# A change to a kernel

A Trainium2 kernel in raw Bass. Each change is traced through the code before it is run; then its result is given, and at the end why.

## The inputs

From the reference program:

~~~python
D_MODEL = 1024
BATCH = 1
SEQ = 2048
DEPTH = 1
CHUNK = 64
Q_BLOCK = 128
EPS = 1e-6
MLA_HEADS = 8
MLA_NOPE = 64
MLA_ROPE = 32
MLA_V = 64
MLA_QK = MLA_NOPE + MLA_ROPE
Q_LORA = 768
KV_LORA = 256
ROPE_THETA = 10000.0
MLA_WIDTH = MLA_HEADS * MLA_V
HG_HEADS = 8
HG_DK = 64
HG_DV = 64
HG_KEY_WIDTH = HG_HEADS * HG_DK
HG_WIDTH = HG_HEADS * HG_DV
HG_BLOCK = 32
N_BRANCH = 2
IN_SPLITS = (Q_LORA, KV_LORA, MLA_ROPE, MLA_WIDTH,
             HG_KEY_WIDTH, HG_KEY_WIDTH, HG_WIDTH, HG_WIDTH,
             N_BRANCH * D_MODEL)
D_IN = sum(IN_SPLITS)
kernel_name = "hybrid_mla_hgrn2_gated_merge"
_drawn_inputs = setup_inputs
def setup_inputs(seed: int = 0) -> dict:
    key = jax.random.key(seed)
    ks = jax.random.split(key, 14)
    def nrm(k, shape, fan_in):
        return jax.random.normal(k, shape, jnp.float32) * (fan_in ** -0.5)
    def gain(k, shape):
        return 1.0 + 0.02 * jax.random.normal(k, shape, jnp.float32)
    return {
        "x": jax.random.normal(ks[0], (BATCH, SEQ, D_MODEL), jnp.float32),
        "g_pre": gain(ks[1], (DEPTH, D_MODEL)),
        "w_in": nrm(ks[2], (DEPTH, D_MODEL, D_IN), D_MODEL),
        "b_gate": 0.01 * jax.random.normal(ks[3], (DEPTH, N_BRANCH * D_MODEL), jnp.float32),
        "g_q": gain(ks[4], (DEPTH, Q_LORA)),
        "w_uq": nrm(ks[5], (DEPTH, Q_LORA, MLA_HEADS * MLA_QK), Q_LORA),
        "g_kv": gain(ks[6], (DEPTH, KV_LORA)),
        "w_ukv": nrm(ks[7], (DEPTH, KV_LORA, MLA_HEADS * (MLA_NOPE + MLA_V)), KV_LORA),
        "lb_logits": 0.1 * jax.random.normal(ks[8], (DEPTH + 1, HG_KEY_WIDTH), jnp.float32),
        "g_hgrn": gain(ks[9], (DEPTH, HG_DV)),
        "w_branch_a": nrm(ks[10], (DEPTH, MLA_WIDTH, D_MODEL), MLA_WIDTH),
        "w_branch_b": nrm(ks[11], (DEPTH, HG_WIDTH, D_MODEL), HG_WIDTH),
        "w_out": nrm(ks[12], (DEPTH, D_MODEL, D_MODEL), D_MODEL),
        "g_post": gain(ks[13], (DEPTH, D_MODEL)),
    }
def setup_inputs(seed=0):
    import zlib
    import numpy as np
    out = dict(_drawn_inputs(seed))
    spreads = {}
    factors = {'b_gate': 8.0, 'g_q': 8.0, 'g_kv': 8.0, 'g_hgrn': 3.768, 'g_post': 3.88}
    for name, (base, spread) in spreads.items():
        noise = np.random.default_rng([zlib.crc32(name.encode()), seed]).standard_normal(out[name].shape)
        drawn = base * np.exp(spread * noise) if base else spread * noise
        out[name] = __import__('jax').numpy.asarray(drawn.astype(out[name].dtype))
    for name, factor in factors.items():
        out[name] = (out[name] * factor).astype(out[name].dtype)
    return out
~~~

## The kernel

This version passes the check below. Parts that the changes do not touch are left out, as marked.

~~~python
import numpy as np
import concourse.bass as bass
from concourse import mybir
from contextlib import ExitStack
from collections import namedtuple
F32 = mybir.dt.float32
F32R = mybir.dt.float32r
ALU = mybir.AluOpType
ACT = mybir.ActivationFunctionType
AX = mybir.AxisListType
ds = bass.ds
P = 128
S = 2048
D = 1024
KD = D // P
TT = S // P
BLK = 512
NB = S // BLK
TPB = BLK // P
# ... lines 20 to 43 left out
N_LORA = KQ + KKV
# ... lines 45 to 55 left out
def three_products(pe, out, a, b, first, last):
    (a_hi, a_lo), (b_hi, b_lo) = a, b
    pe.matmul(out, a_hi, b_hi, start=first, stop=False)
# ... lines 59 to 64 left out
def input_projection(nc, hT_hi, hT_lo, shared, x, g_pre, w_in, b_gate, lb_logits, g_hgrn, ident_d, causal_d,
                     projT, gateTok, hgTok, rsRow, rsTok):
    sems = []
    with ExitStack() as ctx:
        def sb(name, shape, dt=F32):
            return ctx.enter_context(nc.sbuf_tensor(name, shape, dt))
        def sem(name):
            sems.append(nc.alloc_semaphore(name))
            return sems[-1]
        with nc.sbuf_tensor("x_even", [P, TPB, D], F32) as x_even, nc.sbuf_tensor("x_odd", [P, TPB, D], F32) as x_odd:
# ... lines 75 to 80 left out
        v_raw = [shared.v_raw0, sb("v_raw1", [P, D])]
# ... lines 82 to 84 left out
        gain = sb("gain", [P, KD])
# ... lines 86 to 88 left out
        rstd = sb("rstd", [P, TT])
# ... lines 90 to 94 left out
        bank = ctx.enter_context(nc.psum_tensor("bankA", [P, 8, BLK], F32))
        const_in = sem("const_in")
        const_set = sem("const_set")
        waited_pool = sem("waited_pool")
        x_in = [[sem(f"x_in{g}{j}") for j in range(TPB)] for g in range(2)]
# ... lines 100 to 112 left out
        stored = [sem(f"stored{i}") for i in range(4)]
# ... lines 114 to 147 left out
        with nc.Block() as block:
            @block.sync
            def _(sp):
                def load_next_constants():
# ... lines 152 to 157 left out
                    sp.dma_start(shared.gain[:], g_hgrn[0:1, :].to_broadcast([P, VD])).then_inc(next_const, 16)
# ... lines 159 to 165 left out
                for g in range(NB):
# ... lines 167 to 170 left out
                    for j in range(TPB):
                        t = g * TPB + j
                        sp.dma_start(x_tile[g % 2][:, j], x[t * P:(t + 1) * P, :]).then_inc(x_in[g % 2][j], 16)
                        if t == 1:
                            sp.dma_start(ident[:], ident_d).then_inc(const_in, 16)
                            sp.dma_start(gain[:], g_pre.rearrange("o (k p) -> p (o k)", p=P),
                                         allow_slow_non_contiguous=True).then_inc(const_in, 16)
# ... lines 178 to 191 left out
                def store_values(first, end):
                    for t in range(first, end):
# ... lines 194 to 204 left out
                for s in stored:
# ... lines 206 to 213 left out
            def _(pool):
# ... lines 215 to 217 left out
                pool.tensor_scalar(ones_r[:], ones[:], 1.0, None, ALU.mult).then_inc(const_set, 1)
                def split_tile(u, n, arrived):
# ... lines 220 to 222 left out
                    pool.tensor_scalar(w_hi[:, u], w_raw[:, u], 1.0, None, ALU.mult).then_inc(w_hi_ready, 1)
# ... lines 224 to 233 left out
                pool.tensor_scalar(w_hi[:, 0, :, 0:ROPE], w_raw[:, 0, :, 0:ROPE], 1.0, None, ALU.mult).then_inc(w_hi_ready, 1)
# ... lines 235 to 241 left out
                with pool.Fori(0, len(SEG_COLS)) as s:
                    for k in range(KD):
# ... lines 244 to 250 left out
                        pool.tensor_scalar(wt_hi[:, k], wt_raw[:, u], 1.0, None, ALU.mult).then_inc(wt_hi_ready, 1)
# ... lines 252 to 257 left out
                pool.tensor_scalar(shared.next_w[1], shared.next_w[0], 1.0, None, ALU.mult).then_inc(next_w_hi, 1)
# ... lines 259 to 263 left out
            def _(act):
# ... lines 265 to 267 left out
                def squares(g, j):
                    n = g * TPB + j
                    act.wait_ge(x_in[g % 2][j], g // 2 * 16 + 16)
                    act.activation(stage[:, 0:2].rearrange("p a n -> p (a n)"), x_tile[g % 2][:, j], ACT.Square,
                                   accum_out=ss[:, n:n + 1]).then_inc(sq_done, 1)
                    act.wait_ge(sq_done, n + 1)
                    act.activation(std[:, n:n + 1], ss[:, n:n + 1], ACT.Sqrt, bias=eps[:, 0:1], scale=1.0 / D)\
                       .then_inc(std_ready, 1)
                def round_half(g, half):
                    if g + half == 0:
                        act.wait_ge(const_in, 32)
                    act.wait_ge(xT_done, 2 * g + half + 1)
                    for k in range(half * KD // 2, (half + 1) * KD // 2):
                        act.activation(hT_hi[:, k, g * BLK:(g + 1) * BLK], bank[:, B_XT + k % 4], ACT.Copy,
                                       scale=gain[:, k:k + 1]).then_inc(hT_hi_ready, 1)
                for g in range(NB + 1):
                    for half in range(2):
                        if g == 1:
                            round_half(0, half)
                        if g < NB:
                            for j in range(half * TPB // 2, (half + 1) * TPB // 2):
                                squares(g, j)
                        if g > 1:
                            round_half(g - 1, half)
                def latent_square(n, blk, src):
# ... lines 293 to 300 left out
                    act.activation(dst, src, ACT.Square).then_inc(c_sq_ready, 1)
# ... lines 302 to 320 left out
                def tile_out(n, u, func, sums=False, rows=P):
                    for blk in range(NB):
                        act.wait_ge(fm_done, n * NB + (8 + blk + 1))
                        act.wait_ge(stored[blk], n * 16 + 16)
# ... lines 325 to 329 left out
                        act.dma_start(projT[ds(n, 1), 0:rows, blk * BLK:(blk + 1) * BLK].rearrange("o p n -> (o p) n"),
                                      stage[0:rows, blk]).then_inc(stored[blk], 16)
# ... lines 332 to 334 left out
                for s in stored:
# ... lines 336 to 358 left out
                with act.Fori(1, len(SEG_COLS)) as s:
                    for t in range(TT):
                        act.wait_ge(tm_done, s * TT + (TT + t + 1))
                        act.wait_ge(stored[t % 4], s * (TT // 4 * 16) + (N_TILES + t // 4 + 1 - TT // 4) * 16)
                        act.activation(stage[:, t % 4], bank[:, t % 8], ACT.Copy).then_inc(tm_free, 1)
                        act.wait_ge(tm_free, s * TT + (8 + t + 1))
                        act.dma_start(gateTok[ds(s - 1, 1), t].rearrange("o p n -> (o p) n"), stage[:, t % 4])\
                           .then_inc(stored[t % 4], 16)
                act.wait_ge(c_stored, 32)
                for s in stored:
                    act.wait_ge(s, 16 * (1 + N_TILES + (len(SEG_COLS) - 1) * TT // 4))
            @block.vector
            def _(dve):
                dve.wait_ge(const_in, 32)
                def normalise(g, j):
                    n = g * TPB + j
                    dve.wait_ge(std_ready, n + 2)
                    dve.reciprocal(rstd[:, n:n + 1], std[:, n:n + 1]).then_inc(rstd_ready, 1)
                    dve.wait_ge(rstd_ready, n + 1)
                    dve.tensor_scalar(x_tile[g % 2][:, j], x_tile[g % 2][:, j], rstd[:, n:n + 1], None, ALU.mult)\
                       .then_inc(xn_ready, 1)
                def lo_half(g, half):
                    for k in range(half * KD // 2, (half + 1) * KD // 2):
                        dve.wait_ge(hT_hi_ready, g * KD + (k + 1))
                        cols = slice(g * BLK, (g + 1) * BLK)
                        dve.scalar_tensor_tensor(hT_lo[:, k, cols], bank[:, B_XT + k % 4], gain[:, k:k + 1],
                                                 hT_hi[:, k, cols].bitcast(F32), ALU.mult, ALU.subtract).then_inc(hT_lo_ready, 1)
# ... lines 386 to 394 left out
                for n in SUMMED:
                    g = int(n < KQ)
                    for blk in range(NB):
# ... lines 398 to 401 left out
                        dve.tensor_tensor(c_squares[:, g, cols], c_squares[:, g, cols], c_square[:, m % 2], ALU.add)\
# ... lines 403 to 411 left out
                dve.tensor_scalar(c_rstd[:, TT:2 * TT], c_rstd[:, TT:2 * TT], -SCALE, None, ALU.mult).then_inc(c_rstd_step, 1)
# ... lines 413 to 418 left out
                dve.tensor_tensor(lb_tmp[:, 1], lb_in[:, 0], lb_in[:, 1], ALU.add).then_inc(lb_step, 1)
# ... lines 420 to 422 left out
                dve.tensor_tensor(lb, lb_in[:, 0], lb_tmp[:, 2], ALU.mult).then_inc(lb_step, 1)
                dve.wait_ge(lb_step, 5)
                dve.tensor_scalar(span, lb, -1.0, 1.0, ALU.mult, ALU.add).then_inc(lb_step, 1)
# ... lines 426 to 431 left out
            def _(pe):
                pe.wait_ge(const_in, 32)
# ... lines 434 to 469 left out
                def latent_sums(x):
# ... lines 471 to 475 left out
                    for t in range(TPB):
                        at, rows = 2 * (x * TPB + t), slice(t * P, (t + 1) * P)
                        pe.matmul(bank[:, B_NORM, at:at + 2], c_sum_hi[:, x % 2, rows], ones_r[:], start=True, stop=False, skip_group_check=True)
                        last = pe.matmul(bank[:, B_NORM, at:at + 2], c_sum_lo[:, x % 2, rows], ones_r[:], start=False, stop=True,
# ... lines 480 to 548 left out
class Shared:
    def __init__(self, nc, ctx):
        def sb(name, shape, dt=F32):
            return ctx.enter_context(nc.sbuf_tensor("shared_" + name, shape, dt))
# ... lines 553 to 557 left out
        self.gain = sb("gain", [P, VD])
# ... lines 559 to 568 left out
        self.v_raw0 = sb("v_raw0", [P, D])
# ... lines 570 to 574 left out
class Small:
    def __init__(self, nc, ctx):
        def sb(name, shape, dt=F32):
            return ctx.enter_context(nc.sbuf_tensor("small_" + name, shape, dt))
# ... lines 579 to 583 left out
        self.chunk_min = sb("chunk_min", [P, 2, NB])
        self.least = sb("least", [P, 2])
# ... lines 586 to 588 left out
def merge_logits_and_recurrence(nc, hT_hi, hT_lo, shared, w_in, projT, hgTok, oB, w_ukv, g_kv):
    UNITS = PAIRS * NB
    CPB = BLK // HG_BLOCK
# ... lines 592 to 595 left out
    with ExitStack() as ctx:
        def sb(name, shape, dt=F32):
            return ctx.enter_context(nc.sbuf_tensor("d_" + name, shape, dt))
        def sem(name):
            sems.append(nc.alloc_semaphore("d_" + name))
            return sems[-1]
# ... lines 602 to 623 left out
        ident, causal, bias, gain, lb, span = shared.ident, shared.causal, shared.bias, shared.gain, shared.lb, shared.span
        inside = sb("inside", [P, BLK], mybir.dt.bfloat16)
        eps = sb("eps", [P, 1])
        bank = ctx.enter_context(nc.psum_tensor("bankD", [P, 8, BLK], F32))
        B_SCORE, B_TURN, B_UPD = 2, (4, 7), 5
# ... lines 629 to 637 left out
        stored = [sem("stored0"), sem("stored1")]
# ... lines 639 to 690 left out
        with nc.Block() as block:
# ... lines 692 to 767 left out
            def _(act):
                act.preload_act_table_set("natural_log_exp_and_others")
                act.wait_ge(const_set, 7)
                def logits(n, j):
                    act.wait_ge(prod_done, n * NB + (4 + j + 1))
                    act.wait_ge(stored[j % 2], n * 32 + (j // 2 + 1) * 16)
# ... lines 774 to 776 left out
                    act.dma_start(projT[ds(n + T_ML, 1), :, j * BLK:(j + 1) * BLK].rearrange("o p n -> (o p) n"), stage[:, j % 2])\
                       .then_inc(stored[j % 2], 16)
                for s in stored:
# ... lines 780 to 851 left out
                for s in stored:
                    act.wait_ge(s, 16 + 16 * UNITS * NB // 2)
            @block.vector
            def _(dve):
# ... lines 856 to 864 left out
                def lower_bounded(pair, u, trips):
                    dve.wait_ge(qf_in[u], trips * 32 + 32)
                    dve.tensor_scalar(f_in2[:, u], f_in2[:, u], span[:, ds(pair, 1)], lb[:, ds(pair, 1)], ALU.mult, ALU.add)\
                       .then_inc(f_ready, 1)
                def accumulated(n, blk):
# ... lines 870 to 872 left out
                    dve.tensor_tensor_scan(cum[:], inside[:], e[:], 0.0 if blk == 0 else carry[:, 0:1], ALU.mult, ALU.add)\
                       .then_inc(cum_ready, 1)
                    dve.tensor_scalar(f_in2[:, blk % 2], f_in2[:, blk % 2], -1.0, 1.0, ALU.mult, ALU.add).then_inc(k_ready, 1)
# ... lines 876 to 884 left out
                def decayed_q(n, u):
                    dve.wait_ge(up_ready, n + 1)
                    dve.tensor_tensor(q_in2[:, u], q_in2[:, u], e[:], ALU.mult).then_inc(q_ready, 1)
                def decayed_k(n, u):
                    dve.wait_ge(k_ready, n + 1)
                    dve.wait_ge(down_ready, n + 1)
                    dve.tensor_tensor(e[:], f_in2[:, u], e[:], ALU.mult).then_inc(kd_ready, 1)
                def unit(pair, blk, n, more):
# ... lines 893 to 919 left out
                    dve.tensor_tensor_scan(flat, flat, decay[:].rearrange("p v c -> p (v c)"), 0.0, ALU.add, ALU.mult)\
# ... lines 921 to 930 left out
                    for hh in range(2):
                        dve.wait_ge(o_lo_ready, n * 2 + (hh + 1))
                        dve.tensor_tensor(o_sum[:, hh], bank[:, B_TURN[hh]].rearrange("p (t n) -> p t n", n=P)[:, :, 0:VD],
                                          o_lo[:, hh], ALU.add).then_inc(o_sum_ready, 1)
# ... lines 935 to 937 left out
                    dve.tensor_tensor(o_lo[:], o_sum[:], o_sum[:], ALU.mult).then_inc(sq_ready, 1)
                    dve.wait_ge(sq_ready, n + 1)
                    dve.reduce_sum(mean[:].rearrange("p (h t) -> p h t", h=2), o_lo[:], AX.X).then_inc(mean_ready, 1)
                    dve.wait_ge(rms_ready, n + 1)
                    dve.tensor_tensor(o_sum[:].rearrange("p h t n -> p (h t) n"), o_sum[:].rearrange("p h t n -> p (h t) n"),
                                      rms[:].unsqueeze(2).to_broadcast([P, 2 * TPB, VD]), ALU.mult).then_inc(normed, 1)
                    dve.wait_ge(normed, n + 1)
                    dve.wait_ge(o_stored, n * 16 + 16)
                    dve.tensor_tensor(o_out[:].rearrange("p t h n -> p h t n"), o_sum[:],
                                      gain[:].unsqueeze(1).unsqueeze(1).to_broadcast([P, 2, TPB, VD]), ALU.mult).then_inc(o_ready, 1)
# ... lines 948 to 959 left out
            def _(pe):
                def scores(n):
# ... lines 962 to 997 left out
                def from_states(n):
                    pe.wait_ge(s_lo, n + 1)
                    for c in range(CPB):
                        own = slice(c * HG_BLOCK, (c + 1) * HG_BLOCK)
                        for half in range(2):
                            for hh in range(2):
                                end = half == 1 and c == CPB - 1
                                last = pe.matmul(bank[:, B_SCORE + hh, own], s_hl[HALVES[hh], c].rearrange("p a n -> p (a n)"),
                                                 qd[HALVES[hh], half, own], start=False, stop=end, skip_group_check=True)
                                if end:
# ... lines 1008 to 1019 left out
                with pe.Fori(0, UNITS) as n:
                    for g in range(NB * KD):
# ... lines 1022 to 1024 left out
                        if g == AT_SCORES:
                            scores(n)
# ... lines 1027 to 1047 left out
def latent_projections(nc, small, shared, projT, rsRow, rsTok, g_q, w_uq, rope_d, ident_d, qnT, qpT, knT, kpT, vTok):
# ... lines 1049 to 1053 left out
    RING, OUTS, TURNED = 6, 4, 5
# ... lines 1055 to 1061 left out
    TILES = (tuple(range(KQ, N_LORA)), tuple(range(KQ)))
    N_WKV, N_WQ = 2 * KKV, 3 * KQ
    sems = []
    with ExitStack() as ctx:
        def sb(name, shape, dt=F32):
            return ctx.enter_context(nc.sbuf_tensor("b_" + name, shape, dt))
        def sem(name):
            sems.append(nc.alloc_semaphore("b_" + name))
            return sems[-1]
# ... lines 1071 to 1094 left out
        gain = sb("gain", [P, N_LORA])
        rstd = sb("rstd", [P, TT])
        bank = ctx.enter_context(nc.psum_tensor("bankB", [P, 8, BLK], F32))
        const_in = sem("const_in")
# ... lines 1099 to 1115 left out
        stored = [sem(f"stored{i}") for i in range(OUTS)]
# ... lines 1117 to 1135 left out
        def gain_of(k):
            return gain[:, k:k + 1] if k < KQ else shared.kv_gain[:, k - KQ:k - KQ + 1]
# ... lines 1138 to 1157 left out
        for blk in (0, 1):
# ... lines 1159 to 1168 left out
        def banks_read(pe):
            pe.wait_ge(const_in, 32)
            pe.wait_ge(turned_ready, turn_use(Q, NB - 1, Q_EV - 1) + 1)
        def sync(sp, attend):
            def load_c(blk, g):
                first, end = TILES[g][0], TILES[g][-1] + 1
                sp.dma_start(c_lo[blk % 2][:, first:end].bitcast(F32),
                             projT[first:end, :, block_cols(blk)].rearrange("k p n -> p k n")).then_inc(c_in[blk % 2][g], 16)
# ... lines 1177 to 1184 left out
            def store(g, blk, i):
# ... lines 1186 to 1190 left out
                for part in range(2):
# ... lines 1192 to 1200 left out
                    dma.then_inc(stored[e % OUTS], 16)
            def stored_up_to(n):
                for slot, s in enumerate(stored):
                    sp.wait_ge(s, 32 * ((n - slot + OUTS - 1) // OUTS))
            load_rs(0, KV)
            sp.dma_start(gain[:, 0:KQ], g_q.rearrange("o (k p) -> p (o k)", p=P),
                         allow_slow_non_contiguous=True).then_inc(wq_in, 16)
            sp.dma_start(rstd[:], rsTok).then_inc(const_in, 16)
            sp.dma_start(ident[:], ident_d).then_inc(const_in, 16)
# ... lines 1210 to 1228 left out
        def gpsimd(pool, attend):
# ... lines 1230 to 1248 left out
            def stored_up_to(n):
                for slot, s in enumerate(stored):
                    pool.wait_ge(s, 32 * ((n - slot + OUTS - 1) // OUTS))
# ... lines 1252 to 1274 left out
        def scalar(act, attend):
# ... lines 1276 to 1285 left out
            def evict(g, blk, i):
                e = number(g, blk, i)
                if e >= OUTS:
                    act.wait_ge(stored[e % OUTS], e // OUTS * 32)
                if g == KV and i >= V_AT:
                    t = blk * TPB + i - V_AT
                    act.wait_ge(const_in, 32)
                    act.wait_ge(prod_done, e + 1)
                    act.activation(out[:, e % OUTS].rearrange("p a (h c n) -> p (a h) c n", c=2, n=VD)[:, :, 0],
                                   per_head(bank[:, bank_of(e)], VD), ACT.Copy, scale=rstd[:, t:t + 1]).then_inc(v_hi, 1)
# ... lines 1296 to 1323 left out
        def vector(dve, attend):
            def split_weights(m):
                hi, lo, raw, n, k = W_PARTS[m]
                dve.wait_ge(w_hi_ready, m + 1)
                dve.scalar_tensor_tensor(per_head(lo, n), raw, gain_of(k), per_head(hi, n).bitcast(F32),
                                         ALU.mult, ALU.subtract).then_inc(w_ready, 1)
# ... lines 1330 to 1334 left out
            def scaled_table(blk):
                dve.wait_ge(cs_in, 16 * 2 * HEADS * (blk + 1))
                dve.wait_ge(rs_in[blk % 2][Q], blk // 2 * 16 + 16)
                for part in range(2):
                    dve.tensor_tensor(cs_q[:, part], cos_sin[:, part], rs[:, Q, blk % 2], ALU.mult).then_inc(cs_ready, 1)
# ... lines 1340 to 1342 left out
            def scale(g, blk, i):
# ... lines 1344 to 1347 left out
                dve.tensor_tensor(turned[:, use % TURNED], bank[:, bank_of(e)], rs[:, g, blk % 2], ALU.mult).then_inc(turned_ready, 1)
            def split_value(blk, i):
# ... lines 1350 to 1352 left out
                dve.scalar_tensor_tensor(o[:, :, 1], per_head(bank[:, bank_of(e)], VD), rstd[:, t:t + 1],
                                         o[:, :, 0].bitcast(F32), ALU.mult, ALU.subtract).then_inc(v_lo, 1)
# ... lines 1355 to 1359 left out
            def rotate(blk):
# ... lines 1361 to 1367 left out
                dve.tensor_tensor(y1, x1, cs_q[:, 0], ALU.mult).then_inc(cross_ready, 1)
                dve.tensor_tensor(cross[:, 1], x1, cs_q[:, 1], ALU.mult).then_inc(cross_ready, 1)
                dve.wait_ge(prod_done, e2 + 1)
                dve.tensor_tensor(cross[:, 0], x2, cs_q[:, 1], ALU.mult).then_inc(cross_ready, 1)
                turn_free(u2)
                dve.tensor_tensor(y2, x2, cs_q[:, 0], ALU.mult).then_inc(cross_ready, 1)
                dve.wait_ge(cross_ready, blk * 4 + 4)
                dve.tensor_tensor(y1, y1, cross[:, 0], ALU.subtract).then_inc(turned_ready, 1)
                dve.tensor_tensor(y2, y2, cross[:, 1], ALU.add).then_inc(turned_ready, 1)
            def turn_shared_key(y):
                if y == 0:
                    dve.wait_ge(k_in, 16 * 6 * NB)
                    dve.tensor_tensor(k_x[:], k_x[:], k_t[:], ALU.add).then_inc(k_step, 1)
# ... lines 1381 to 1383 left out
                dve.tensor_tensor(k_t[:, 0], k_x[:, y], k_cs[:, 0], ALU.mult).then_inc(k_step, 1)
                dve.tensor_tensor(k_t[:, 1], k_x[:, 1 - y], k_cs[:, 1], ALU.mult).then_inc(k_step, 1)
                dve.wait_ge(k_step, y * 2 + 3)
                dve.tensor_tensor(k_t[:, 0], k_t[:, 0], k_t[:, 1], (ALU.subtract, ALU.add)[y]).then_inc(k_turned, 1)
# ... lines 1388 to 1395 left out
            for g, blk in BLOCKS:
                for i in range(EVICTIONS[g]):
# ... lines 1398 to 1420 left out
                    for y, (of, at, _) in enumerate(KEY_TURNS):
                        if (g, blk) == (of, at) and i in (0, 2):
# ... lines 1423 to 1483 left out
def attention(nc, small, latent, qnT, qpT, knT, kpT, vTok, ident_d, oA):
    STEPS = attention_schedule()
    CHUNK_AT, CHUNKS = {}, 0
    PIECE_AT, PIECES = {}, 0
    TURN_AT, TURNS = {}, 0
    TILE_AT, TILES = {}, 0
    for i in range(TT):
        for c in range(i // TPB + 1):
            CHUNK_AT[i, c] = CHUNKS
            CHUNKS += 1
        for piece in range(i // (2 * TPB) + 1):
            PIECE_AT[i, piece] = PIECES
            PIECES += 1
# ... lines 1497 to 1504 left out
    def s_bank(i, c):
        b, r = i // TPB, i % TPB
        return (c + (r if b == 0 else 2 * (r % 2) if b == 1 else 3 * r if b == 2 else 0)) % 4
    def chunks_of(i, piece):
        b = i // TPB
        cut = min(1 if s_bank(i, 0) == 3 else 2, b + 1)
        return (0, cut) if piece == 0 else (cut, b + 1)
    def pieces_before(i, c):
        need = 0
        for (t, piece), at in PIECE_AT.items():
            if t < i:
                used = {s_bank(t, x) for x in range(*chunks_of(t, piece))}
                if s_bank(i, c) in used:
                    need = max(need, at + 1)
        return need or PIECE_AT[TT - 1, s_bank(i, c) // 2] + 1 - PIECES
    def width(i, c):
        return BLK if c < i // TPB else (i % TPB + 1) * P
    sems = []
    with ExitStack() as ctx:
        def sb(name, shape, dt=F32):
            return ctx.enter_context(nc.sbuf_tensor(name, shape, dt))
        def sem(name):
            sems.append(nc.alloc_semaphore("c_" + name))
            return sems[-1]
# ... lines 1529 to 1533 left out
            q_sb.append(sb(f"q_sb{u}", [P, 2, S], F32R))
        probs = [sb(f"probs{b}", [P, TPB, (b + 1) * BLK]) for b in range(NB)]
        pT = sb("pT", [P, RING, 2, BLK], F32R)
        oT = sb("oT", [P, BLK])
        o_out = sb("o_out", [P, 2, TPB, VD])
        ident, fold, early_q, late_k, mask_raw = small.ident, small.fold, small.early_q, small.late_k, small.mask_raw
        chunk_min, least, sums, total, inv = small.chunk_min, small.least, small.sums, small.total, small.inv
        turn_first = ctx.enter_context(nc.psum_tensor("turn_first", [P, BLK], F32))
        o_acc = ctx.enter_context(nc.psum_tensor("o_acc", [P, BLK], F32))
        scores = ctx.enter_context(nc.psum_tensor("scores", [P, 4, BLK], F32))
        turn_rest = ctx.enter_context(nc.psum_tensor("turn_rest", [P, 2, BLK], F32))
        turn = [turn_first[:], turn_rest[:, 0], turn_rest[:, 1]]
        const_in = sem("const_in")
        const_set = sem("const_set")
        mask_set = sem("mask_set")
        first_k = sem("first_k")
        first_v = sem("first_v")
        first_q = [sem(f"first_q{blk}") for blk in range(NB)]
        head_in = [sem("head_in0"), sem("head_in1")]
        head_done = sem("head_done")
        qk_done = sem("qk_done")
        chunk_min_done = sem("chunk_min_done")
        least_ready = sem("least_ready")
        exp_done = sem("exp_done")
        turned = sem("turned")
        hi_ready = sem("hi_ready")
        turn_read = sem("turn_read")
        pv_done = sem("pv_done")
        o_copied = sem("o_copied")
        total_ready = sem("total_ready")
        inv_ready = sem("inv_ready")
        o_ready = sem("o_ready")
        o_stored = [sem("o_stored0"), sem("o_stored1")]
        def is_first(h):
            return isinstance(h, int) and h == 0
        def load_first_keys(sp):
            for half in range(2):
                sp.dma_start(fold[half * VD:(half + 1) * VD, :], ident_d[0:VD, 0:VD]).then_inc(const_in, 16)
            for part in range(2):
                sp.dma_start(k_sb[0][0:NOPE, part].bitcast(F32), knT[0, part, 0:NOPE]).then_inc(first_k, 16)
        def load_first_values(sp):
            sp.dma_start(v_sb[0][:].bitcast(F32), vTok[:, :, 0:P].rearrange("t p n -> p t n")).then_inc(first_v, 16)
        def load_first_shared_key(sp):
# ... lines 1577 to 1593 left out
            if pe is not None:
                pe.sem_inc(pv_done, 1 + RING)
        def queries(pe, h, i, u):
            b, r = i // TPB, i % TPB
            rows = slice(i * P, (i + 1) * P)
            q = q_sb[u][0:QK, 0, rows], q_sb[u][0:QK, 1, rows]
            for c in range(b + 1):
                n = width(i, c)
                cols = slice(c * BLK, c * BLK + n)
                dst = scores[:, s_bank(i, c), 0:n]
                if not is_first(h) or pieces_before(i, c) > 0:
                    pe.wait_ge(exp_done, h * PIECES + (pieces_before(i, c) + 1))
                diagonal = c == b
                last = three_products(pe, dst, q, (k_sb[u][0:QK, 0, cols], k_sb[u][0:QK, 1, cols]), True, not diagonal)
                if diagonal:
                    last = pe.matmul(dst[:, n - P:n], early_q[:], late_k[:], start=False, stop=True)
                last.then_inc(qk_done, 1)
        def minima(dve, h, i):
            b = i // TPB
            if not is_first(h) or i >= 2:
                dve.wait_ge(least_ready, h * TT + (i - 1))
            for c in range(b + 1):
                dve.wait_ge(qk_done, h * CHUNKS + (CHUNK_AT[i, c] + 1))
                dve.tensor_reduce(chunk_min[:, i % 2, c:c + 1], scores[:, s_bank(i, c), 0:width(i, c)], AX.X, ALU.min)\
                   .then_inc(chunk_min_done, 1)
            dve.wait_ge(chunk_min_done, h * CHUNKS + (CHUNK_AT[i, b] + 1))
            if not is_first(h) or i >= 2:
                before = (i - 2) % TT
                at = PIECE_AT[before, before // (2 * TPB)] - (PIECES if i < 2 else 0)
                dve.wait_ge(exp_done, h * PIECES + (at + 2))
            dve.tensor_reduce(least[:, i % 2:i % 2 + 1], chunk_min[:, i % 2, 0:b + 1], AX.X, ALU.min).then_inc(least_ready, 1)
        def exponentials(act, h, i, piece):
            b, r = i // TPB, i % TPB
            first, end = chunks_of(i, piece)
            n = min(end * BLK, (i + 1) * P) - first * BLK
            bank = s_bank(i, first)
            src = scores[:].rearrange("p b n -> p (b n)")[:, bank * BLK:bank * BLK + n]
            if piece == 0:
                act.wait_ge(least_ready, h * TT + (i + 1))
                if r == 0 and i < LED and not is_first(h):
                    act.wait_ge(turned, h * TURNS + (TURN_AT[b, TPB * (b + 1) - 1] + 1 - TURNS))
            act.activation(probs[b][:, r, first * BLK:first * BLK + n], src, ACT.Exp,
                           bias=least[:, i % 2:i % 2 + 1], scale=-1.0,
                           accum_out=sums[:, b, r, piece:piece + 1]).then_inc(exp_done, 1)
        LAST = HEADS - 1
        def first_slot_read(engine):
            engine.wait_ge(head_done, LAST)
        def block_turned(engine, b):
            engine.wait_ge(turned, LAST * TURNS + (TURN_AT[b, TPB * (b + 1) - 1] + 1))
        def scores_done(engine):
            engine.wait_ge(qk_done, HEADS * CHUNKS)
        def scores_read(engine):
            engine.wait_ge(exp_done, HEADS * PIECES + 1)
# ... lines 1647 to 1653 left out
        def first_scores(pe, i):
            if i == 0:
                pe.wait_ge(const_in, 32)
# ... lines 1657 to 1663 left out
        def first_exponentials(act, i):
            for piece in range(i // (2 * TPB) + 1):
                exponentials(act, 0, i, piece)
# ... lines 1667 to 1702 left out
        def masks(pool):
# ... lines 1704 to 1708 left out
            pool.tensor_scalar(early_q[:], mask_raw[:, 0], 1.0, None, ALU.mult).then_inc(const_set, 1)
            pool.tensor_scalar(late_k[:], mask_raw[:, 1], 1.0, None, ALU.mult).then_inc(const_set, 1)
        def scalar(act, output):
            def hi_part(h, tile):
                b, j = tile
                r0 = max(0, j - TPB * b)
                at = TILE_AT[tile]
                act.wait_ge(turned, h * TURNS + (TURN_AT[tile] + 1))
                act.wait_ge(pv_done, h * TILES + (at + 2))
                act.activation(pT[:, at % RING, 0, r0 * P:], turn[TURN_AT[tile] % TURN_RING][:, r0 * P:], ACT.Copy)\
# ... lines 1719 to 1741 left out
        def vector(dve, output):
            def lo_part(h, tile):
                b, j = tile
                r0 = max(0, j - TPB * b)
                at = TILE_AT[tile]
                dve.wait_ge(hi_ready, h * TILES + (at + 1))
                dve.tensor_tensor(pT[:, at % RING, 1, r0 * P:], turn[TURN_AT[tile] % TURN_RING][:, r0 * P:],
                                  pT[:, at % RING, 0, r0 * P:].bitcast(F32), ALU.subtract).then_inc(turn_read, 1)
            def inverse(h, b):
                n = h * NB + (b + 1)
                if b >= 2:
                    dve.tensor_tensor(total[:], sums[:, b, :, 0], sums[:, b, :, 1], ALU.add).then_inc(total_ready, 1)
# ... lines 1754 to 1757 left out
            def outputs(h, b):
                at = TURN_AT["o", b]
                n = h * NB + (b + 1)
                dve.wait_ge(inv_ready, n)
                dve.wait_ge(turned, h * TURNS + (at + 1))
                dve.wait_ge(o_stored[b % 2], h * 32 + (b // 2 * 16 + 16))
                dve.tensor_tensor(o_out[:, b % 2], turn[at % TURN_RING][:, 0:TPB * VD].rearrange("p (t n) -> p t n", n=VD),
                                  inv[:].unsqueeze(2).to_broadcast([P, TPB, VD]), ALU.mult).then_inc(o_ready, 1)
# ... lines 1766 to 1782 left out
        def tensor(pe, output):
            def transposes(h, tile):
                b, j = tile
                at = TURN_AT[tile]
                if at < 3:
                    pe.wait_ge(turn_read, h * TURNS + 1)
                else:
                    pe.wait_ge(turn_read, h * TURNS + (at - 1))
                if j == 0 or j >= TPB * b:
                    i = TPB * b + (TPB - 1 if j == 0 else j - TPB * b)
                    pe.wait_ge(exp_done, h * PIECES + (PIECE_AT[i, i // (2 * TPB)] + 2))
                for r in range(max(0, j - TPB * b), TPB):
                    last = pe.transpose(turn[at % TURN_RING][:, r * P:(r + 1) * P], probs[b][:, r, j * P:(j + 1) * P], ident[:])
                last.then_inc(turned, 1)
            def values(h, tile, u):
                b, j = tile
                r0 = max(0, j - TPB * b)
                at = TILE_AT[tile]
# ... lines 1801 to 1804 left out
                end = TPB * (b + 1) - 1
                pe.matmul(dst, v_sb[u][:, j], pT[:, at % RING, 0, r0 * P:], start=j == 0, stop=False)
                pe.matmul(dst, v_sb[u][:, j], pT[:, at % RING, 1, r0 * P:], start=False, stop=j == end)\
                  .then_inc(pv_done, 1)
            latent.banks_read(pe)
            def head(pair, u, more):
                h = pair * 2 + u
                before = []
                for step, (i, tiles, done, o_block) in enumerate(STEPS):
# ... lines 1814 to 1839 left out
                    if o_block is not None:
                        at = TURN_AT["o", o_block]
                        pe.wait_ge(o_copied, h * NB + (o_block + 2))
                        pe.wait_ge(turn_read, h * TURNS + (at - 1))
                        for r in range(TPB):
                            last = pe.matmul(turn[at % TURN_RING][:, r * VD:(r + 1) * VD], oT[:, r * P:(r + 1) * P], fold[:], start=r == 0,
# ... lines 1846 to 1856 left out
    return sems, Attend(sync=sync, masks=masks, scalar=scalar, vector=vector, tensor=tensor,
                        load_first_keys=load_first_keys, load_first_values=load_first_values, load_first_shared_key=load_first_shared_key,
                        load_first_queries=load_first_queries, first_counts=first_counts,
                        first_scores=first_scores, first_minima=first_minima, first_exponentials=first_exponentials,
                        first_slot_read=first_slot_read, block_turned=block_turned, scores_done=scores_done, scores_read=scores_read,
                        tiles_read=tiles_read, banks_read=banks_read, out_stored=out_stored, steps=len(STEPS))
def merge_and_output(nc, small, attend, x, oA, oB, gateTok, projT, w_branch_a, w_branch_b, w_out, g_post, result):
    sems = []
    with ExitStack() as ctx:
        def sb(name, shape, dt=F32):
            return ctx.enter_context(nc.sbuf_tensor("e_" + name, shape, dt))
        def sem(name):
            sems.append(nc.alloc_semaphore("e_" + name))
            return sems[-1]
        wb_raw = sb("wb_raw", [P, 2, 2, KW, P])
        wb_hi = sb("wb_hi", [P, 2, 2, KW, P], F32R)
        wb_lo = sb("wb_lo", [P, 2, 2, KW, P], F32R)
        with nc.sbuf_tensor("e_second_branch", [P, TPB, 2, BLK], F32) as second_branch:
            pass
        mT_0 = sb("mT_0", [P, KD // 2, 2, BLK], F32R)
        wo_hi = sb("wo_hi", [P, KD, D], F32R)
        y = sb("y", [P, 2, D])
        with nc.sbuf_tensor("e_first_branch", [P, TPB, 2, BLK], F32) as first_branch:
            pass
        mT_1 = sb("mT_1", [P, KD // 2, 2, BLK], F32R)
        uT = sb("uT", [P, 2, KW, 2, BLK], F32R)
        wo_lo = sb("wo_lo", [P, KD, D], F32R)
        o_in = sb("o_in", [P, 2, BLK])
        g_in = sb("g_in", [P, 2, BLK])
        l_in = sb("l_in", [P, 2, 2, BLK])
        x_in = sb("x_in", [P, D])
        gain = sb("gain", [P, D])
        part_a = sb("part_a", [P, BLK])
        part_b = sb("part_b", [P, BLK])
        sg = sb("sg", [P, 2, BLK])
        u = sb("u", [P, TPB, BLK])
        eps = sb("eps", [P, 1])
        ss = sb("ss", [P, 2])
        std = sb("std", [P, 1])
        rstd = sb("rstd", [P, 1])
        ident = small.ident
        mT = [half[:, m] for half in (mT_0, mT_1) for m in range(KD // 2)]
        first_in = [branch[:, t] for branch in (first_branch, second_branch) for t in range(TPB)]
        bank = ctx.enter_context(nc.psum_tensor("bankE", [P, 8, BLK], F32))
        B_TURN, PAIR_AT = 2, (0, 6)
        const_in = sem("const_in")
# ... lines 1903 to 1919 left out
        pair_done = sem("pair_done")
# ... lines 1921 to 1929 left out
        y_scaled = sem("y_scaled")
        y_ready = sem("y_ready")
        stored = [sem("stored0"), sem("stored1")]
        PAIRS_PB = KD + TPB
# ... lines 1934 to 1942 left out
        def first_counts(sp, dve, pe):
            if sp is not None:
                for s in stored:
# ... lines 1946 to 1951 left out
            if pe is not None:
                pe.sem_inc(turned, 4)
                pe.sem_inc(uT_lo, 4)
                pe.sem_inc(pair_done, 6)
# ... lines 1956 to 1975 left out
        def round_weights(act, blk, m):
            blk, m = blk + m // KD, m % KD
            act.wait_ge(wb_in[m % 2], blk * (16 * KD) + (m // 2 + 1) * 32)
            act.wait_ge(pair_done, blk * PAIRS_PB + (m + 5 if m >= 2 else m + 5 - TPB))
# ... lines 1980 to 1986 left out
        def round_uT(act, blk, p, br):
            for k in range(KW):
                act.wait_ge(turned, blk * (2 * KW) + (p * KW + k + 5))
                if k == 0:
                    act.wait_ge(pair_done, blk * PAIRS_PB + (6 - TPB))
# ... lines 1992 to 2023 left out
        def sync(sp):
# ... lines 2025 to 2036 left out
            sp.dma_start(gain[:], g_post[0:1, :].to_broadcast([P, D])).then_inc(const_in, 16)
            for b in range(2):
                attend.out_stored(sp, NB - 2 + b)
            def block_io(blk, more):
# ... lines 2041 to 2049 left out
                for t in range(TPB):
                    sp.wait_ge(y_ready, blk * TPB + (t + 1))
                    sp.dma_start(result[ds(blk * BLK + t * P, P), :], y[:, t % 2]).then_inc(stored[t % 2], 16)
                    if t < TPB - 1 or more:
                        sp.dma_start(x_in[:], x[ds(blk * BLK + (t + 1) * P, P), :]).then_inc(x_arrived, 16)
# ... lines 2055 to 2057 left out
            sp.dma_start(x_in[:], x[0:P, :]).then_inc(x_arrived, 16)
# ... lines 2059 to 2061 left out
            for s in stored:
                sp.wait_ge(s, 16 + 16 * TT // 2)
        def gpsimd(pool):
            pool.memset(eps[:], EPS).then_inc(const_set, 1)
            def gate_by_itself(p):
                q = tile_at(p)
                pool.wait_ge(first_arrived[q], 32)
                pool.tensor_tensor(first_in[q][:, 0], first_in[q][:, 0], first_in[q][:, 1], ALU.mult).then_inc(gated, 1)
# ... lines 2070 to 2078 left out
            for p in range(Q):
# ... lines 2080 to 2082 left out
                pool.tensor_tensor(first_in[q][:, 0], first_in[q][:, 0], u[:, p % TPB], ALU.mult).then_inc(u_ready, 1)
# ... lines 2084 to 2091 left out
        def scalar(act):
            def sigmoid_of_gate(blk, q):
                act.wait_ge(og_in[q % 2], blk * (16 * Q) + ((q // 2 + 1) * 32 - 16 * Q))
                act.wait_ge(u_ready, blk * Q + (q + 1))
                act.activation(sg[:, q % 2], g_in[:, q % 2], ACT.Sigmoid).then_inc(sg_ready, 1)
            act.wait_ge(const_set, 1)
            def block_work(blk, more, first=False):
                for m in range(KD):
                    act.wait_ge(l_arrived[m % 2], blk * (16 * KD) + (m // 2 + 1) * 32)
                    act.activation(l_in[:, m % 2], l_in[:, m % 2], ACT.Sigmoid).then_inc(l_ready, 1)
                    if m < KD - 2 or more:
                        round_weights(act, blk, m + 2)
                    act.wait_ge(m_ready, blk * KD + (m + 1))
                    if m == 0:
                        act.wait_ge(pair_done, blk * PAIRS_PB + 6)
                    act.activation(mT[m][:, 0], part_a[:], ACT.Copy).then_inc(m_hi, 1)
                    if more and m < EARLY:
                        sigmoid_of_gate(blk + 1, m)
                    if first:
                        act.wait_ge(wo_in[m % 2], 16 * (m // 2 + 1))
                        act.activation(wo_hi[:, m], y[:, m % 2], ACT.Copy).then_inc(wo_rounded, 1)
                for t in range(TPB):
                    act.wait_ge(pair_done, blk * PAIRS_PB + (KD + t + 7))
                    slot = (KD + t) % 2
                    act.wait_ge(stored[t % 2], blk * 32 + (t // 2 + 1) * 16)
                    act.wait_ge(std_ready, blk * TPB + (t + 1))
                    act.activation(y[:, t % 2], bank[:, PAIR_AT[slot]:PAIR_AT[slot] + 2].rearrange("p b n -> p (b n)"), ACT.Square,
                                   accum_out=ss[:, 0:1]).then_inc(ss_ready, 1)
                    act.wait_ge(ss_ready, blk * TPB + (t + 1))
                    act.wait_ge(rstd_ready, blk * TPB + (t + 1))
                    act.activation(std[:], ss[:, 0:1], ACT.Sqrt, bias=eps[:, 0:1], scale=1.0 / D).then_inc(std_ready, 1)
                    if more and t in TURN_AFTER:
                        round_uT(act, blk + 1, TURN_AFTER.index(t), TURN_AFTER.index(t))
                    if more and t == 0:
                        for q in range(EARLY, Q):
                            sigmoid_of_gate(blk + 1, q)
            block_work(0, True, True)
            with act.Fori(1, NB - 1) as blk:
                block_work(blk, True)
            block_work(NB - 1, False)
        def vector(dve):
            def gate(blk, q):
                dve.wait_ge(sg_ready, blk * Q + (q + 1))
                dve.tensor_tensor(sg[:, q % 2], sg[:, q % 2], g_in[:, q % 2], ALU.mult).then_inc(gated, 1)
                if q % TPB == 0:
                    dve.wait_ge(turned, blk * (2 * KW) + (q // TPB * KW + 4))
                dve.wait_ge(gated, blk * Q + (q + 1))
                dve.tensor_tensor(u[:, q % TPB], sg[:, q % 2], o_in[:, q % 2], ALU.mult).then_inc(u_ready, 1)
# ... lines 2140 to 2147 left out
            def block_work(blk, more, first=False):
                for m in range(KD):
                    dve.wait_ge(pair_done, blk * PAIRS_PB + (m + 7))
                    dve.wait_ge(l_ready, blk * KD + (m + 1))
                    slot = m % 2
                    dve.wait_ge(m_lo, blk * KD + (m + 1))
                    dve.tensor_tensor(part_a[:], bank[:, PAIR_AT[slot]], l_in[:, slot, 0], ALU.mult).then_inc(parts_ready, 1)
                    dve.tensor_tensor(part_b[:], bank[:, PAIR_AT[slot] + 1], l_in[:, slot, 1], ALU.mult).then_inc(parts_ready, 1)
                    dve.wait_ge(parts_ready, blk * (2 * KD) + (2 * m + 2))
                    dve.sem_inc(pair_free, 1)
                    dve.tensor_tensor(part_a[:], part_a[:], part_b[:], ALU.add).then_inc(m_ready, 1)
                    if m < KD - 2 or more:
                        split_weights(blk * KD + (m + 2), m % 2)
                    dve.wait_ge(m_hi, blk * KD + (m + 1))
                    dve.tensor_tensor(mT[m][:, 1], part_a[:], mT[m][:, 0].bitcast(F32), ALU.subtract).then_inc(m_lo, 1)
                    if more and m < TPB:
                        gate(blk + 1, m)
                    if first:
                        split_w_out(m)
                for t in range(TPB):
                    slot = (KD + t) % 2
                    dve.wait_ge(std_ready, blk * TPB + (t + 2))
                    dve.reciprocal(rstd[:], std[:]).then_inc(rstd_ready, 1)
                    dve.wait_ge(rstd_ready, blk * TPB + (t + 2))
                    dve.wait_ge(const_in, 16)
                    dve.scalar_tensor_tensor(y[:, t % 2], bank[:, PAIR_AT[slot]:PAIR_AT[slot] + 2].rearrange("p b n -> p (b n)"), rstd[:, 0:1],
                                             gain[:], ALU.mult, ALU.mult).then_inc(y_scaled, 1)
                    dve.wait_ge(y_scaled, blk * TPB + (t + 1))
                    dve.sem_inc(pair_free, 1)
                    dve.wait_ge(x_arrived, blk * (16 * TPB) + (16 * t + 16))
                    dve.tensor_tensor(y[:, t % 2], y[:, t % 2], x_in[:], ALU.add).then_inc(y_ready, 1)
                    if more and t in TURN_AFTER:
                        split_uT(dve, blk + 1, TURN_AFTER.index(t), TURN_AFTER.index(t))
                    if more and t == 0:
                        for q in range(TPB, Q):
                            gate(blk + 1, q)
            block_work(0, True, True)
            with dve.Fori(1, NB - 1) as blk:
                block_work(blk, True)
            block_work(NB - 1, False)
        def tensor(pe):
            attend.banks_read(pe)
            def block_work(blk, more):
                pe.wait_ge(uT_lo, blk * (2 * KW) + (2 * KW + 4))
                for m in range(KD):
                    pe.wait_ge(wb_ready, blk * KD + (m + 1))
                    pe.wait_ge(pair_free, blk * PAIRS_PB + (m + 1))
                    slot = m % 2
                    for br in range(2):
                        for k in range(KW):
                            last = three_products(pe, bank[:, PAIR_AT[slot] + br], (wb_hi[:, slot, br, k], wb_lo[:, slot, br, k]),
                                                  (uT[:, br, k, 0], uT[:, br, k, 1]), k == 0, k == KW - 1)
                    last.then_inc(pair_done, 1)
                for t in range(TPB):
                    slot = (KD + t) % 2
                    rows = slice(t * P, (t + 1) * P)
                    pe.wait_ge(pair_free, blk * PAIRS_PB + (KD + t + 1))
                    for half in range(2):
                        cols = slice(half * BLK, (half + 1) * BLK)
                        for k in range(KD):
# ... lines 2208 to 2210 left out
                            last = three_products(pe, bank[:, PAIR_AT[slot] + half], (mT[k][:, 0, rows], mT[k][:, 1, rows]),
                                                  (wo_hi[:, k, cols], wo_lo[:, k, cols]), k == 0, k == KD - 1)
                    last.then_inc(pair_done, 1)
# ... lines 2214 to 2294 left out
def kernel(**inputs):
# ... lines 2296 to 2307 left out
    args.append(nc.dram_tensor("out_0_dram", (S, D), F32, kind="ExternalOutput").ap())
    hybrid_mla_hgrn2_gated_merge(nc, *args)
    r = run_bass_kernel_spmd(nc, [arrays], core_ids=[0])
    return r.results[0]["out_0_dram"].reshape(1, S, D)
~~~

## The check

Each version is built for the chip and then run in the instruction-level simulator with its race detector on. The run must end, and the outputs must be finite and agree with the reference within bounds. A version can fail by a data race, a semaphore race, a deadlock, NaN or inf, wrong values, a read of memory that it has not written, or a refusal by the build. The simulator fills memory that was never written with NaN and refuses most reads of bytes that still belong to an earlier tile. The race detector takes semaphore waits and drains, with what follows from them, as order. Queue order serves between TensorE's matmuls and transposes, except in the row-tile case below; on another engine it does not order a compute instruction's write after an earlier compute instruction's read, whatever the distance. It also counts as data races, when nothing orders them, two engines on one PSUM bank and 32-partition quadrant, reads included; two matmuls from different row tiles of one tiling mode into one bank and quadrant; and two Pool instructions in which different Q7 cores both read or both write the same 16 partitions, the cores being counted from each operand's start partition. A wait on an engine's compute instruction covers its earlier compute instructions. Most reads of SBUF or PSUM bytes last written under another tensor's name are refused, padding included.

## Change 1, to the kernel above

~~~diff
--- before.py
+++ after.py
@@ -1875,6 +1875,7 @@
             pass
         mT_0 = sb("mT_0", [P, KD // 2, 2, BLK], F32R)
         wo_hi = sb("wo_hi", [P, KD, D], F32R)
+        squares = sb("squares", [P, D], mybir.dt.bfloat16)
         y = sb("y", [P, 2, D])
         with nc.sbuf_tensor("e_first_branch", [P, TPB, 2, BLK], F32) as first_branch:
             pass
@@ -2113,9 +2114,8 @@
                 for t in range(TPB):
                     act.wait_ge(pair_done, blk * PAIRS_PB + (KD + t + 7))
                     slot = (KD + t) % 2
-                    act.wait_ge(stored[t % 2], blk * 32 + (t // 2 + 1) * 16)
                     act.wait_ge(std_ready, blk * TPB + (t + 1))
-                    act.activation(y[:, t % 2], bank[:, PAIR_AT[slot]:PAIR_AT[slot] + 2].rearrange("p b n -> p (b n)"), ACT.Square,
+                    act.activation(squares[:], bank[:, PAIR_AT[slot]:PAIR_AT[slot] + 2].rearrange("p b n -> p (b n)"), ACT.Square,
                                    accum_out=ss[:, 0:1]).then_inc(ss_ready, 1)
                     act.wait_ge(ss_ready, blk * TPB + (t + 1))
                     act.wait_ge(rstd_ready, blk * TPB + (t + 1))
@@ -2166,16 +2166,18 @@
                         split_w_out(m)
                 for t in range(TPB):
                     slot = (KD + t) % 2
+                    dve.wait_ge(const_in, 16)
+                    dve.wait_ge(stored[t % 2], blk * 32 + (t // 2 + 1) * 16)
+                    dve.wait_ge(pair_done, blk * PAIRS_PB + (KD + t + 7))
+                    dve.tensor_tensor(y[:, t % 2], bank[:, PAIR_AT[slot]:PAIR_AT[slot] + 2].rearrange("p b n -> p (b n)"), gain[:], ALU.mult)\
+                       .then_inc(y_scaled, 1)
                     dve.wait_ge(std_ready, blk * TPB + (t + 2))
                     dve.reciprocal(rstd[:], std[:]).then_inc(rstd_ready, 1)
                     dve.wait_ge(rstd_ready, blk * TPB + (t + 2))
-                    dve.wait_ge(const_in, 16)
-                    dve.scalar_tensor_tensor(y[:, t % 2], bank[:, PAIR_AT[slot]:PAIR_AT[slot] + 2].rearrange("p b n -> p (b n)"), rstd[:, 0:1],
-                                             gain[:], ALU.mult, ALU.mult).then_inc(y_scaled, 1)
                     dve.wait_ge(y_scaled, blk * TPB + (t + 1))
                     dve.sem_inc(pair_free, 1)
                     dve.wait_ge(x_arrived, blk * (16 * TPB) + (16 * t + 16))
-                    dve.tensor_tensor(y[:, t % 2], y[:, t % 2], x_in[:], ALU.add).then_inc(y_ready, 1)
+                    dve.scalar_tensor_tensor(y[:, t % 2], y[:, t % 2], rstd[:, 0:1], x_in[:], ALU.mult, ALU.add).then_inc(y_ready, 1)
                     if more and t in TURN_AFTER:
                         split_uT(dve, blk + 1, TURN_AFTER.index(t), TURN_AFTER.index(t))
                     if more and t == 0:
~~~

### Trace

1. Hunks in order.
 - `squares` is added, [P, 1024] bf16, 2048 B per partition, between `wo_hi` and `y`.
 - ACT tail loop: the `stored[t % 2]` wait goes, and Square writes `squares[:]` instead of `y[:, t % 2]`. It still reads banks `PAIR_AT[slot]` and the next one.
 - DVE tail loop: the `const_in`, `stored` and new `pair_done` waits precede a new `tensor_tensor` (bank times `gain` into `y`, `y_scaled` +1). The old bank read after `rstd_ready` goes. The last add becomes `scalar_tensor_tensor` with `rstd` and `x_in`.

2. Space in the merge phase, KW = 512/128 = 4. In KiB: `wb_*` 24, `mT_0` 16, `wo_hi` 32, `y` 8, `mT_1` 16, `uT` 32, `wo_lo` 32, `o_in` 4, `g_in` 4, `l_in` 8, `x_in` 4, `gain` 4, `part_a`/`part_b` 4, `sg` 4, `u` 8. That is 200 KiB = 204800 B. Adding 2048 gives 206848, plus about 24 B of statistics. The usable space is about 208 KiB, leaving about 6000 B. Part of `Small` is left out; by their uses, ident, fold, masks and sums are about 3 KiB. No overflow is shown.

3. Does the 2 KiB shift upset the overlay on attention? If allocation is stacked, 24+16 KiB end at 40 and `wo_hi` ends at 72; `y` moves from 72 to 74, and `first_branch` from 80 to 82..98. The attention list has `probs` 8, 16, 24 and 32 KiB, but its first allocations and the early-load waits are left out. This remains undecided.

4. Operands. Square reads fp32 PSUM and writes bf16 SBUF, both legal for ScalarE; its result is unused and the sum leaves through `accum_out`. The new DVE op has one PSUM input and one SBUF input, `gain`, so the limit of one PSUM tensor input holds. The final op has `y` and `x_in` in SBUF and a [P,1] scalar. (bank·gain)·rstd + x equals the former value up to rounding.

5. The `y` slot. For t = 0, blk = 0: `stored[0]` >= 16; t = 2: >= 32; blk = 1, t = 0: >= 48. These are the values ACT used to wait for, now ahead of the DVE write. In block 0, `y` also carries `w_out` pieces: ACT's m = 7 copy and DVE's `split_w_out(7)` read them. Could the new write beat ACT's copy? PE's first output product needs `mT` and the wo halves; its waits at the left-out lines are not visible, but `wo_lo` for m = 7 depends on `wo_hi`, hence on the copy. A later `pair_done` would cover it.

6. Is `rstd` safe? `reciprocal` waits `std_ready` >= t+2, and the final op follows the `rstd_ready` >= t+2 wait. At the next t, `reciprocal` overwrites `rstd`, which the previous final op reads. Square t waits only the previous `std_ready`, and Sqrt t waits `rstd_ready` >= t+1, which is reciprocal t−1, not the final op. Previously the `y_scaled` wait covered the last reader of `rstd`; now its last reader signals `y_ready`. DVE has no printed wait on `y_ready`; the `stored` wait for t+1 concerns the other slot. So this write after read on one engine is unordered unless a left-out line helps: a second suspicion.

7. What orders the two bank readers? Take blk = 0, t = 0: slot = 8 % 2 = 0, banks 0 and 1. ACT waits `pair_done` >= 0+8+0+7 = 15 and `std_ready` >= 1, then reads banks 0 and 1. DVE waits `const_in` >= 16, `stored[0]` >= 16 and `pair_done` >= 15, then reads the same banks. The ACT increment that could order DVE is `ss_ready` or `std_ready` >= 2; DVE's `std_ready` wait now stands after its bank read. ACT's Square has no wait on `y_scaled`.

8. Middle trip, blk = 1, t = 1: slot 1, banks 6 and 7, both engines at `pair_done` >= 12+16 = 28. ACT has `std_ready` >= 6, an ACT count. Last trip, blk = 3, t = 3: slot 1, both at 36+18 = 54, `std_ready` >= 16 on ACT. The same gap appears each time. In the old code `std_ready` >= t+2, after Square through `ss_ready`, preceded the DVE bank read.

9. The Trainium skill's PSUM page says ScalarE and VectorE on one bank and quadrant collide, reads against reads included. All 128 partitions are used, so every quadrant is shared, and both engines are released by the same PE increment.

10. Bank release: `pair_free` follows only `y_scaled`, but the `std_ready` wait before it covers ACT's Square, so PE cannot overwrite early.

11. Ranking: the unordered ACT/DVE bank reads occur at the first output tile on every schedule. The `rstd` overwrite comes a tile later and is also a data race. Layout trouble is unproven. The forecast is a data race, as a PSUM bank conflict.

Verdict before the run: it fails with a data race (chance of passing: 3 in 100).

### Result

The version failed with a data race.

~~~text
PsumBankConflict: PSUM bank conflict (core 0): Activation READ(bankE) and the earlier DVE READ(bankE) both use PSUM bank 0, partitions 0-31, and nothing orders them: the earlier instruction is DVE instruction #1646 and engine Activation is only synchronized with DVE instructions through #1645.
Prior Instruction I-8904 : DVE TensorTensor wait:S[e_pair_done]>=15 out=[dt.float32@e_y_set:[[2048, 128], [1, 1024]]] in=[dt.float32@bankE_set:[[4096, 128], [1, 1024]], dt.float32@e_gain_set:[[1024, 128], [1, 1024]]] op=AluOpType.mult  update:S[e_y_scaled]++1
Current Instruction I-7230 : ACT Activation wait:S[e_std_ready]>=1 out=[dt.bfloat16@e_squares_set:[[1024, 128], [1, 1024]], dt.float32@e_ss_set:[[2, 128], [1, 1]]] in=[dt.float32@bankE_set:[[4096, 128], [1, 1024]], 0, 1, 0] func=ActivationFunctionType.Square  update:S[e_ss_ready]++1
~~~

## Trying a fix

Steps 7 to 9 found this fault: DVE #1646 is the new product, released by `e_pair_done` >= 15, and ACT's Square waits only `e_std_ready` >= 1; both read bank 0. `ss_ready` must precede the product. Step 6's unordered `rstd` overwrite needs an earlier `y_scaled` wait.

~~~diff
--- before.py
+++ after.py
@@ -2170,10 +2170,11 @@
                     dve.wait_ge(stored[t % 2], blk * 32 + (t // 2 + 1) * 16)
                     dve.wait_ge(pair_done, blk * PAIRS_PB + (KD + t + 7))
+                    dve.wait_ge(ss_ready, blk * TPB + (t + 1))
                     dve.tensor_tensor(y[:, t % 2], bank[:, PAIR_AT[slot]:PAIR_AT[slot] + 2].rearrange("p b n -> p (b n)"), gain[:], ALU.mult)\
                        .then_inc(y_scaled, 1)
+                    dve.wait_ge(y_scaled, blk * TPB + (t + 1))
                     dve.wait_ge(std_ready, blk * TPB + (t + 2))
                     dve.reciprocal(rstd[:], std[:]).then_inc(rstd_ready, 1)
                     dve.wait_ge(rstd_ready, blk * TPB + (t + 2))
-                    dve.wait_ge(y_scaled, blk * TPB + (t + 1))
                     dve.sem_inc(pair_free, 1)
                     dve.wait_ge(x_arrived, blk * (16 * TPB) + (16 * t + 16))
~~~

Square number blk * 4 + t + 1 now ends before the product reads its banks. The product's completion covers the previous final op, so the moved `y_scaled` wait orders the `rstd` overwrite. Square depends only on earlier DVE work, so no cycle of waits appears. The remaining risk is `squares` and the shifted tensors on attention's old bytes; the first run reached the first output tile without a layout complaint, which makes that unlikely. Chance of passing: 88 in 100.

The patched version passed the check.

The run confirms that the patched version passes; it was not run on a chip. The patch cures the fault. It gives up the product's overlap with Square, and the moved `y_scaled` wait also holds `reciprocal` until the product ends. No run tested the `y_scaled` move alone. "waits only `e_std_ready` >= 1" is false: Square also follows `pair_done` >= 15. "Square depends only on earlier DVE work" is false: it waits on PE's `pair_done` and ACT's `std_ready` too, still without a cycle.

## Why change 1 failed

The rule that decides is on the Trainium skill's PSUM page: two engines on one bank and 32-partition quadrant need an order, reads included. Before the change, the `std_ready` >= t + 2 wait, reached through Square's `ss_ready` and Sqrt, gave it.

A chip could be harmed too: the page measures `PSUM_COLLISION`, status 1004 and mostly wrong read data for overlapping ScalarE and VectorE reads. This kernel was not run on one.

The trace in hindsight. The forecast was right. Step 7 decided it, with step 9's rule; the counts 15, 28 and 54 recount correctly.

Step 11 is false in "The `rstd` overwrite comes a tile later". After t = 0 with `more`, the printed `gate(blk + 1, q)` calls wait on DVE's own `gated`, issued after the final op, so they cover its `rstd` read. Step 6's "unordered unless a left-out line helps" missed this too. Its "Square t waits only the previous `std_ready`" is false as well: Square also waits `pair_done`, as step 7 says, though that wait does not cover the previous final op. Its doubt holds after t = 1 and t = 2 in every block, and after t = 0 in the last block, where `more` is false. No run showed that race. In the patched version the next tile's product comes after the final op in DVE's order, and the `y_scaled` wait on it now stands before `reciprocal`, so it covers the `rstd` read.

Steps 2, 3 and 5 lean on left-out lines; the patched version keeps `squares` and passed, so the added 2 KiB fits and upsets no overlay.

To carry over. When a PSUM read is moved ahead of a semaphore wait, check whether that wait was what separated it from another engine's read of the same bank and quadrant. When the last reader of a reused scalar moves to another semaphore, check who waits on that one.
